# A change to a kernel

A Trainium2 kernel in raw Bass. Each change is traced through the code before it is run; then its result is given, and at the end why.

## The inputs

From the reference program:

~~~python
D_MODEL = 1024
BATCH = 1
SEQ = 256
DEPTH = 2
CHUNK = 64
N_MIXERS = 2
CONV_WIDTH = 31
HGRN_EXPAND = 128
HGRN_HEADS = D_MODEL // HGRN_EXPAND
HEAD_K = HGRN_EXPAND
HEAD_V = D_MODEL // HGRN_HEADS
FFN_DIM = 2816
N_EXPERTS = 8
TOP_K = 2
EXPERT_DIM = 3584
N_EVEN = (DEPTH + 1) // 2
N_ODD = DEPTH // 2
EPS = 1e-6
kernel_name = "hybrid_conformer_hgrn2_moe_trunk"
_drawn_inputs = setup_inputs
def setup_inputs(seed: int = 0) -> dict:
    key = jax.random.key(seed)
    ks = jax.random.split(key, 24)
    d, f32 = D_MODEL, jnp.float32
    def nrm(k, shape, fan_in, scale=1.0):
        return jax.random.normal(k, shape, f32) * (scale * fan_in ** -0.5)
    def gain(k, shape):
        return 1.0 + 0.05 * jax.random.normal(k, shape, f32)
    def bias(k, shape):
        return 0.02 * jax.random.normal(k, shape, f32)
    return {
        "x": jax.random.normal(ks[0], (BATCH, SEQ, d), f32),
        "norm_g": gain(ks[1], (DEPTH, 4, d)),
        "conv_w_in": nrm(ks[2], (N_EVEN, d, 2 * d), d),
        "conv_b_in": bias(ks[3], (N_EVEN, 2 * d)),
        "conv_dw_w": nrm(ks[4], (N_EVEN, CONV_WIDTH, d), CONV_WIDTH),
        "conv_dw_b": bias(ks[5], (N_EVEN, d)),
        "conv_ln_g": gain(ks[6], (N_EVEN, d)),
        "conv_ln_b": bias(ks[7], (N_EVEN, d)),
        "conv_w_out": nrm(ks[8], (N_EVEN, d, d), d),
        "conv_b_out": bias(ks[9], (N_EVEN, d)),
        "hgrn_w_in": nrm(ks[10], (N_ODD, d, 4 * d), d),
        "hgrn_lower_bounds": 0.5 * jax.random.normal(ks[11], (DEPTH, d), f32),
        "hgrn_norm_g": gain(ks[12], (N_ODD, HEAD_V)),
        "hgrn_w_out": nrm(ks[13], (N_ODD, d, d), d),
        "ffn_w_gu": nrm(ks[14], (N_EVEN, d, 2 * FFN_DIM), d),
        "ffn_w_down": nrm(ks[15], (N_EVEN, FFN_DIM, d), FFN_DIM),
        "moe_router": nrm(ks[16], (N_ODD, d, N_EXPERTS), d),
        "moe_w_gu": nrm(ks[17], (N_ODD, N_EXPERTS, d, 2 * EXPERT_DIM), d),
        "moe_w_down": nrm(ks[18], (N_ODD, N_EXPERTS, EXPERT_DIM, d), EXPERT_DIM),
    }
def setup_inputs(seed=0):
    import zlib
    import numpy as np
    out = dict(_drawn_inputs(seed))
    spreads = {}
    factors = {}
    for name, (base, spread) in spreads.items():
        noise = np.random.default_rng([zlib.crc32(name.encode()), seed]).standard_normal(out[name].shape)
        drawn = base * np.exp(spread * noise) if base else spread * noise
        out[name] = __import__('jax').numpy.asarray(drawn.astype(out[name].dtype))
    for name, factor in factors.items():
        out[name] = (out[name] * factor).astype(out[name].dtype)
    return out
~~~

## The kernel

This version passes the check below. Parts that the changes do not touch are left out, as marked.

~~~python
from contextlib import ExitStack
import concourse.bass as bass
from concourse import mybir
F32 = mybir.dt.float32
F32R = mybir.dt.float32r
I32 = mybir.dt.int32
U32 = mybir.dt.uint32
ACT = mybir.ActivationFunctionType
ALU = mybir.AluOpType
AX = mybir.AxisListType
P = 128
EPS = 1e-6
BANK = 512
PIECE = 2048
SCATTER_BANKS = (3, 4, 7, 2)
RAW_RING = 6
SPLIT_RING = 3
def trunk(nc, x, norm_g, conv_w_in, conv_b_in, conv_dw_w, conv_dw_b, conv_ln_g, conv_ln_b,
          conv_w_out, conv_b_out, hgrn_w_in, hgrn_lower_bounds, hgrn_norm_g, hgrn_w_out,
          ffn_w_gu, ffn_w_down, moe_router, moe_w_gu, moe_w_down, out):
    _, S, D = x.shape
    TT = S // P
    KT = D // P
    W = conv_dw_w.shape[1]
    FFN = ffn_w_down.shape[1]
    E = moe_router.shape[2]
    ED = moe_w_down.shape[2]
    HEADS = D // P
    HB = HEADS * TT
    FFN_CHUNK = 256
    FFN_STEPS = FFN // FFN_CHUNK
    MOE_CHUNK = 512
    MOE_STEPS = ED // MOE_CHUNK
    JOBS = 2 * E
    LEVELS = [64, 32, 16, 8, 4, 2, 1]
    assert TT == 2 and KT == 8 and FFN % FFN_CHUNK == 0 and ED % MOE_CHUNK == 0 and FFN_STEPS % 2 == 1
    CONV_IN = 0
    CONV_OUT = CONV_IN + 2 * D * KT * P // (P * PIECE)
    FFN0 = CONV_OUT + D * D // (P * PIECE)
    HGRN_QF = FFN0 + 3 * FFN_STEPS
    HGRN_VG = HGRN_QF + 2 * D * D // (P * PIECE)
    HGRN_OUT = HGRN_VG + 2 * D * D // (P * PIECE)
    MOE = HGRN_OUT + D * D // (P * PIECE)
    EXPERT_PIECES = 6 * MOE_STEPS
    EXPERT_TURNS = EXPERT_PIECES // RAW_RING
    with ExitStack() as ctx:
        def sb(name, shape, dt=F32):
            return ctx.enter_context(nc.sbuf_tensor(name, shape, dt))
        def sem(name):
            return ctx.enter_context(nc.semaphore(name))
# ... lines 51 to 59 left out
        scratch = sb("scratch", [P, 17408])
        cols = sb("cols", [P, 376])
        ident = sb("ident", [P, P])
        ones = sb("ones", [P, P])
        before = sb("before", [P, P])
# ... lines 65 to 95 left out
            def take(cls, n):
                cls.at += n
                assert cls.at <= 17408, cls.at
                return scratch[:, cls.at - n:cls.at]
# ... lines 100 to 136 left out
        level_mask = sb("level_mask", [P, len(LEVELS), P], mybir.dt.uint8)
        prow = s_same[:, 0:3 * P].rearrange("p (a b) -> p a b", a=3)
        psum = ctx.enter_context(nc.psum_tensor("psum", [P, 8, BANK], F32))
        LBD = hgrn_lower_bounds.shape[0]
        NG = 0
        B_IN = NG + 8 * KT
        DW_B = B_IN + 2 * KT
        LN_G = DW_B + KT
        LN_B = LN_G + KT
        LB = LN_B + KT
        ROWS0 = LB + LBD * KT
        TAPS = P
        HALF_W = (W + 1) // 2
        PE_CONV = (3, 5, 7)
        DVE_CONV = (0, 1, 2, 4, 6)
        def tap_col(w, k):
            a, b = divmod(w, HALF_W)
            return TAPS + a * (HALF_W * KT) + b * KT + k
        def group_bank(n):
            return 4 + 2 * (n % 2)
        def norm_no(n, t, pre):
            if n < 0:
                return t
            return TT + 2 * TT * n + (t if n == 3 else 2 * t + pre)
        TURN_BEHIND = (1, 1, 2)
        raw_loaded = [sem(f"raw_loaded{i}") for i in range(RAW_RING)]
        hi_ready = sem("hi_ready")
        lo_ready = sem("lo_ready")
        piece_used = sem("piece_used")
        x_loaded = [sem(f"x_loaded{t}") for t in range(TT)]
        rows_loaded = sem("rows_loaded")
        small_loaded = sem("small_loaded")
        row_loaded = [sem(f"row_loaded{i}") for i in range(2)]
        row_used = [sem(f"row_used{i}") for i in range(2)]
        consts_ready = sem("consts_ready")
        cols_turned = sem("cols_turned")
        cols_ready = sem("cols_ready")
        lb_arg = sem("lb_arg")
        lb_exp = sem("lb_exp")
        dve_step = sem("dve_step")
        act_step = sem("act_step")
        squares_ready = sem("squares_ready")
        gained = sem("gained")
        tile_done = sem("tile_done")
        variance_ready = sem("variance_ready")
        conv_root = sem("conv_root")
        head_root = sem("head_root")
        root_ready = sem("root_ready")
        normed = sem("normed")
        turned = sem("turned")
        turn_hi = sem("turn_hi")
        turn_lo = sem("turn_lo")
        source_ready = sem("source_ready")
        residual_ready = sem("residual_ready")
        glu_sig = sem("glu_sig")
        glu_out = sem("glu_out")
        conv_done = sem("conv_done")
        mean_sum = sem("mean_sum")
        centred = sem("centred")
        conv_squared = sem("conv_squared")
        var_sum = sem("var_sum")
# ... lines 198 to 241 left out
        moe_turned = sem("moe_turned")
        moe_ht_hi = sem("moe_ht_hi")
        moe_ht_lo = sem("moe_ht_lo")
        y_ready = sem("y_ready")
        scattered = sem("scattered")
        acc_added = sem("acc_added")
        moe_done = sem("moe_done")
        out_stored = sem("out_stored")
        block = ctx.enter_context(nc.Block())
        def bank(i, n=1):
            return psum[:, i:i + n, :].rearrange("p b c -> p (b c)")
        @block.sync
        def _(sp):
            def load(p, parts, turns=0):
                if p >= RAW_RING:
                    sp.wait_ge(lo_ready, turns * RAW_RING + (p - RAW_RING + 1))
                for dst, src in parts:
                    sp.dma_start(dst, src).then_inc(raw_loaded[p % RAW_RING], 32 // len(parts))
            def by_channel(p, w, k0, c0, c1=None):
                r = w.rearrange("(k p) n -> p k n", p=P)[:, k0:k0 + 4, :]
                d = raw[:, p % RAW_RING, :].rearrange("p (k n) -> p k n", k=4)
                if c1 is None:
                    return [(d, r[:, :, bass.ds(c0, 512)])]
                return [(d[:, :, 0:256], r[:, :, bass.ds(c0, 256)]), (d[:, :, 256:512], r[:, :, bass.ds(c1, 256)])]
            def by_row(p, w, r0):
                d = raw[:, p % RAW_RING, :].rearrange("p (k n) -> p k n", k=2)
                return [(d, w[bass.ds(r0, 2 * P), :].rearrange("(k p) n -> p k n", p=P))]
            for t in range(TT):
                sp.dma_start(h[:, t, :], x[0, t * P:(t + 1) * P, :]).then_inc(x_loaded[t], 16)
            w = conv_w_in[0]
            order = [(c, kh) for c in range(4) for kh in range(2)]
            pieces = [by_channel(CONV_IN + n, w, 4 * kh, 256 * c, D + 256 * c) for n, (c, kh) in enumerate(order)]
            for p in range(CONV_OUT):
                load(p, pieces[p])
            for n in range(4):
                load(CONV_OUT + n, by_row(CONV_OUT + n, conv_w_out[0], 256 * n))
            gu, dn = ffn_w_gu[0], ffn_w_down[0]
            for kh in range(2):
                load(FFN0 + kh, by_channel(FFN0 + kh, gu, 4 * kh, 0, FFN))
            with sp.Fori(0, FFN_STEPS // 2) as i:
                for j in range(2):
                    p = FFN0 + 2 + 3 * j
                    col = (i * 2 + (1 + j)) * FFN_CHUNK
                    for kh in range(2):
                        load(p + kh, by_channel(p + kh, gu, 4 * kh, col, col + FFN), i)
                    load(p + 2, by_row(p + 2, dn, (i * 2 + j) * FFN_CHUNK), i)
            p = HGRN_QF - 1
            load(p, by_row(p, dn, (FFN_STEPS - 1) * FFN_CHUNK))
            w = hgrn_w_in[0]
            for n, (c, kh) in enumerate(order):
                load(HGRN_QF + n, by_channel(HGRN_QF + n, w, 4 * kh, 256 * c, D + 256 * c))
            for n, (c, kh) in enumerate(order):
                load(HGRN_VG + n, by_channel(HGRN_VG + n, w, 4 * kh, 2 * D + 512 * c))
            for n in range(4):
                load(HGRN_OUT + n, by_row(HGRN_OUT + n, hgrn_w_out[0], 256 * n))
            def expert(e, turns):
                gu, dn = moe_w_gu[0][e, :, :], moe_w_down[0][e, :, :]
                for g in range(2):
                    for kh in range(2):
                        p = MOE + 2 * g + kh
                        load(p, by_channel(p, gu, 4 * kh, g * ED), turns)
                with sp.Fori(1, MOE_STEPS) as c:
                    t = turns + (c - 1)
                    for g in range(2):
                        for kh in range(2):
                            p = MOE + 4 + 2 * g + kh
                            load(p, by_channel(p, gu, 4 * kh, c * MOE_CHUNK + g * ED), t)
                    for n in range(2):
                        p = MOE + 8 + n
                        load(p, by_row(p, dn, (c - 1) * MOE_CHUNK + 256 * n), t)
                for n in range(2):
                    p = MOE + 4 + n
                    load(p, by_row(p, dn, (MOE_STEPS - 1) * MOE_CHUNK + 256 * n), turns + (MOE_STEPS - 1))
            with sp.Fori(0, E) as e:
                expert(e, e * EXPERT_TURNS)
            sp.wait_ge(tables_ready, 1)
            jobs = sp.value_load(jobs_n[0:1, 0:1], min_val=E, max_val=JOBS)
            with sp.If(jobs > E):
                with sp.Fori(0, E) as e:
                    expert(e, (e + E) * EXPERT_TURNS)
            for t in range(TT):
                sp.wait_ge(residual_ready, 3 * TT + t + 1)
                sp.dma_start(out[0, t * P:(t + 1) * P, :], h[:, t, :]).then_inc(out_stored, 16)
            sp.wait_ge(out_stored, TT * 16)
        @block.gpsimd
        def _(pool):
# ... lines 328 to 331 left out
            pool.wait_ge(consts_ready, 2)
            nc.gpsimd.affine_select(out=ident[:], in_=ones[:], compare_op=ALU.is_equal, fill=0.0, base=0,
                                    pattern=[[-1, P]], channel_multiplier=1).then_inc(consts_ready, 1)
            nc.gpsimd.affine_select(out=before[:], in_=ones[:], compare_op=ALU.is_gt, fill=0.0, base=0,
                                    pattern=[[1, P]], channel_multiplier=-1).then_inc(consts_ready, 1)
            def load_row(i, src, n):
                if n:
                    pool.wait_ge(row_used[i], n)
                pool.dma_start(row[:, i, 0:src.shape[-1]], src.partition_broadcast(P)).then_inc(row_loaded[i], 16)
            load_row(0, conv_b_out[0], 0)
            load_row(1, norm_g[0, 1], 0)
            pool.dma_start(router[:], moe_router[0].rearrange("(k p) e -> p k e", p=P)).then_inc(small_loaded, 16)
            load_row(0, hgrn_norm_g[0], 1)
            load_row(1, norm_g[0, 3], 1)
            load_row(1, norm_g[1, 1], 2)
            load_row(0, norm_g[1, 2], 2)
            load_row(1, norm_g[1, 3], 3)
        @block.tensor
        def _(pe):
            mm = nc.tensor.matmul
            def wait_hi(p, turns=0):
                pe.wait_ge(hi_ready, turns * RAW_RING + (p + 1))
            def wait_lo(p, turns=0):
                pe.wait_ge(lo_ready, turns * RAW_RING + (p + 1))
            def turn(n, t, src):
                pe.wait_ge(normed, TT * n + t + 1)
                for k in range(KT):
                    last = nc.tensor.transpose(psum[:, 2 * t + k // 4, (k % 4) * P:(k % 4 + 1) * P],
                                               src[:, t, k * P:(k + 1) * P], ident[:])
                    if k % 4 == 3:
                        last.then_inc(turned, 1)
            def tile_turned(n, t):
                pe.wait_ge(turn_lo, 4 * n + 2 * t + 2)
            def channel_out(p, kh, banks):
                for part, rhss in ((w_hi, (xt_hi, xt_lo)), (w_lo, (xt_hi,))):
                    (wait_hi if part is w_hi else wait_lo)(p)
                    wv = part[:, p % SPLIT_RING, :].rearrange("p (k n) -> p k n", k=4)
                    for kk in range(4):
                        for b in range(4):
                            for rhs in rhss:
                                first = kh == 0 and kk == 0 and b % 2 == 0 and part is w_hi and rhs is xt_hi
                                last = mm(psum[:, banks + b // 2, (b % 2) * S:(b % 2 + 1) * S],
                                          wv[:, kk, b * P:(b + 1) * P], rhs[:, 4 * kh + kk, :],
                                          start=first, stop=kh == 1 and kk == 3 and part is w_lo,
                                          skip_group_check=True)
                last.then_inc(piece_used, 1)
            def token_cols(p, kh, banks, tiles, turns=0, signal=piece_used):
                for part, lhss in ((w_hi, (xt_hi, xt_lo)), (w_lo, (xt_hi,))):
                    (wait_hi if part is w_hi else wait_lo)(p, turns)
                    wv = part[:, p % SPLIT_RING, :].rearrange("p (k n) -> p k n", k=4)
                    for kk in range(4):
                        for t in tiles:
                            for lhs in lhss:
                                last = mm(psum[:, banks[t], :], lhs[:, 4 * kh + kk, t * P:(t + 1) * P], wv[:, kk, :],
                                          start=kh == 0 and kk == 0 and part is w_hi and lhs is xt_hi,
                                          stop=kh == 1 and kk == 3 and part is w_lo)
                if signal is not None:
                    last.then_inc(signal, 1)
            def token_rows(p, operands, banks, tiles, first, final, turns=0, signal=piece_used):
                for part in (w_hi, w_lo):
                    (wait_hi if part is w_hi else wait_lo)(p, turns)
                    wv = part[:, p % SPLIT_RING, :].rearrange("p (k n) -> p k n", k=2)
                    for kk in range(2):
                        for t in tiles:
                            for i, lhs in enumerate(operands(kk, t)[:2 if part is w_hi else 1]):
                                for half in range(2):
                                    last = mm(psum[:, banks + 2 * t + half, :], lhs,
                                              wv[:, kk, half * BANK:(half + 1) * BANK],
                                              start=first and kk == 0 and part is w_hi and i == 0,
                                              stop=final and kk == 1 and part is w_lo)
                if signal is not None:
                    last.then_inc(signal, 1)
            both = tuple(range(TT))
            def last_rows(p0, n0, count):
                for t in both:
                    for n in range(count):
                        done = piece_used if t else (tile_done if n == count - 1 else None)
                        token_rows(p0 + n0 + n, from_xt(2 * (n0 + n)), 4, (t,), False, n == count - 1, signal=done)
            def from_xt(k0):
                return lambda k, t: (xt_hi[:, k0 + k, t * P:(t + 1) * P], xt_lo[:, k0 + k, t * P:(t + 1) * P])
            def conv_taps(i):
                k = PE_CONV[i]
                pe.wait_ge(glu_out, k // 2 + 1)
                for w in range(W):
                    pe.wait_ge(diag_ready, W * i + w + 1)
                    mm(psum[:, 6 + i % 2, 0:S], diag[:, w, :], conv_u[:, k, w:w + S],
                       start=w == 0, stop=w == W - 1).then_inc(diag_used, 1)
            def channel_sum(k):
                if k in PE_CONV:
                    pe.wait_ge(tensor_conv_done, PE_CONV.index(k) + 1)
                else:
                    pe.wait_ge(conv_done, DVE_CONV.index(k) + 1)
                return mm(psum[:, 4, 0:S], ones[:], conv_y[:, k, :], start=k == 0, stop=k == KT - 1)
            pe.wait_ge(consts_ready, 4)
            for t in both:
                turn(0, t, tok)
            pe.wait_ge(rows_loaded, 8 * 16)
            n = (W - HALF_W) * KT
            nc.tensor.transpose(psum[:, 4, 0:ROWS0], prow[0:ROWS0, 0, :], ident[0:ROWS0, 0:ROWS0])
            nc.tensor.transpose(psum[:, 4, P:P + HALF_W * KT], prow[0:HALF_W * KT, 1, :],
                                ident[0:HALF_W * KT, 0:HALF_W * KT])
            nc.tensor.transpose(psum[:, 4, P + HALF_W * KT:P + HALF_W * KT + n], prow[0:n, 2, :],
                                ident[0:n, 0:n]).then_inc(cols_turned, 1)
            for c in range(4):
                if c >= 2:
                    pe.wait_ge(glu_out, c - 1)
                for kh in range(2):
                    if c == 0:
                        tile_turned(0, 1)
                    channel_out(CONV_IN + 2 * c + kh, kh, 2 * (c % 2))
                if c == 2:
                    conv_taps(0)
            conv_taps(1)
            for k in range(4):
                channel_sum(k)
            conv_taps(2)
            for k in range(4, KT):
                last = channel_sum(k)
            last.then_inc(mean_sum, 1)
            for k in range(KT):
                pe.wait_ge(conv_squared, k + 1)
                last = mm(psum[:, 5, 0:S], ones[:], conv_sq[:, k, :], start=k == 0, stop=k == KT - 1)
            last.then_inc(var_sum, 1)
            for n in range(2):
                pe.wait_ge(conv_lo, n + 1)
                token_rows(CONV_OUT + n, from_xt(2 * n), 4, both, n == 0, False)
            pe.wait_ge(conv_lo, 4)
            last_rows(CONV_OUT, 2, 2)
            def ffn_turn(c):
                pe.wait_ge(ffn_hid, c + 1)
                for k in range(2):
                    for t in range(TT):
                        last = nc.tensor.transpose(psum[:, 2, k * S + t * P:k * S + (t + 1) * P],
                                                   hid[:, t * 256 + k * P:t * 256 + (k + 1) * P], ident[:])
                last.then_inc(ffn_turned, 1)
            def ffn_hidden(k, t):
                return ht_hi[:, k * S + t * P:k * S + (t + 1) * P], ht_lo[:, k * S + t * P:k * S + (t + 1) * P]
            def ffn_step(j, c, i, opens=False):
                p = FFN0 + 2 + 3 * j
                pe.wait_ge(ffn_hid, c + 1)
                token_cols(p, 0, (0, 1), both, i)
                ffn_turn(c)
                token_cols(p + 1, 1, (0, 1), both, i)
                pe.wait_ge(ffn_ht_lo, c + 1)
                token_rows(p + 2, ffn_hidden, 4, both, opens, False, i)
# ... lines 477 to 555 left out
            for t in both:
                tile_turned(4, t)
                ops = ((xt_hi, router_hi), (xt_lo, router_hi), (xt_hi, router_lo))
                for i, (a, b) in enumerate(ops):
                    for k in range(KT):
                        last = mm(psum[:, 7, t * E:(t + 1) * E], a[:, k, t * P:(t + 1) * P], b[:, k, :],
                                  start=i == 0 and k == 0, stop=i == 2 and k == KT - 1)
            last.then_inc(logits_done, 1)
            pe.wait_ge(sel_ready, 1)
# ... lines 565 to 571 left out
            def moe_turn(n):
                pe.wait_ge(moe_hid, n + 2)
                for k in range(4):
                    last = nc.tensor.transpose(psum[:, 2, k * P:(k + 1) * P], hid[:, k * P:(k + 1) * P], ident[:])
                last.then_inc(moe_turned, 1)
            def slot_hidden(k0):
                return lambda k, t: (ht_hi[:, (k0 + k) * P:(k0 + k + 1) * P],
                                     ht_lo[:, (k0 + k) * P:(k0 + k + 1) * P])
            def moe_step(n, turns, opens=False):
                pe.wait_ge(moe_silu, n + 1)
                for kh in range(2):
                    token_cols(MOE + 4 + kh, kh, (0,), (0,), turns)
                moe_turn(n)
                for kh in range(2):
                    token_cols(MOE + 6 + kh, kh, (1,), (0,), turns)
                pe.wait_ge(moe_ht_lo, n + 1)
                for kk in range(2):
                    token_rows(MOE + 8 + kk, slot_hidden(2 * kk), 5, (0,), opens and kk == 0, False, turns)
            def gather(j):
                pe.wait_ge(pick_ready, j + 1)
                for k in range(KT):
                    for t in range(TT):
                        last = mm(psum[:, 3 + k // 4, (k % 4) * P:(k % 4 + 1) * P], mx[:, t, k * P:(k + 1) * P],
                                  pick[:, t, :], start=t == 0, stop=t == TT - 1)
                    if k % 4 == 3:
                        last.then_inc(gathered, 1)
            def scatter(j):
                pe.wait_ge(y_ready, j + 1)
                pe.wait_ge(pick_t_ready, j + 1)
                for t in range(TT):
                    for half in range(2):
                        mm(psum[:, SCATTER_BANKS[2 * t + half], :], pick_t[:, t * P:(t + 1) * P],
                           ysb[:, half * BANK:(half + 1) * BANK], start=True, stop=True).then_inc(scattered, 1)
            gather(0)
            with pe.Fori(0, jobs) as j:
# ... lines 607 to 614 left out
                for t in range(TT):
                    last = nc.tensor.transpose(psum[:, 7, t * P:(t + 1) * P], pick[:, t, :], ident[:])
                last.then_inc(pick_turned, 1)
                moe_step(j * MOE_STEPS, turns, True)
# ... lines 619 to 629 left out
        def _(act):
            fn = nc.scalar.activation
            warmed = [0]
            def hi(p, turns=0):
                act.wait_ge(raw_loaded[p % RAW_RING], turns * 32 + 32 * (p // RAW_RING + 1))
                if p >= SPLIT_RING:
                    act.wait_ge(piece_used, turns * RAW_RING + (p - SPLIT_RING + 1))
                fn(w_hi[:, p % SPLIT_RING, :], raw[:, p % RAW_RING, :], ACT.Copy).then_inc(hi_ready, 1)
            def load_table(func):
                fn(warm[:, warmed[0]:warmed[0] + 1], ones[:, 0:1], func)
                warmed[0] += 1
            def squares(t, src):
                fn(junk[:, t * D:(t + 1) * D], src, ACT.Square, accum_out=ssq[:, t:t + 1]).then_inc(squares_ready, 1)
            def row_root(n, t, pre):
                act.wait_ge(squares_ready, norm_no(n, t, pre) + 1)
                fn(root[:, t:t + 1], ssq[:, t:t + 1], ACT.Sqrt, scale=1.0 / D, bias=eps[:]).then_inc(root_ready, 1)
            def norm_roots(n, source, gain=None):
                for t in range(TT):
                    if n == 0:
                        act.wait_ge(source_ready, t + 1)
                    elif n < 3:
                        act.wait_ge(tile_done, n + 1) if t == 0 else used((0, HGRN_QF - 1, MOE - 1)[n])
                    squares(t, source(t))
                    row_root(n, t, 0)
                    if n < 3:
                        if t:
                            turn_hi_part(n + TURN_BEHIND[n], 0, gain)
                        act.wait_ge(residual_ready, TT * n + t + 1)
                        squares(t, h[:, t, :])
                        row_root(n, t, 1)
            def turn_hi_part(n, t, gain):
                for kh in range(2):
                    act.wait_ge(turned, 4 * n + 2 * t + kh + 1)
                    tokens = slice(t * P, (t + 1) * P)
                    if gain is None:
                        fn(xt_hi[:, 4 * kh:4 * kh + 4, tokens], bank(2 * t + kh).rearrange("p (k s) -> p k s", k=4),
                           ACT.Copy).then_inc(turn_hi, 4)
                    else:
                        for k in range(4 * kh, 4 * kh + 4):
                            fn(xt_hi[:, k, tokens], psum[:, 2 * t + kh, (k % 4) * P:(k % 4 + 1) * P], ACT.Copy,
                               scale=cols[:, gain + k:gain + k + 1]).then_inc(turn_hi, 1)
            def used(p):
                act.wait_ge(piece_used, p + 1)
            first_group = [
                (0, B_IN, norm_g.rearrange("l n (k c) -> (l n k) c", c=P)),
                (B_IN, DW_B, conv_b_in.rearrange("l (k c) -> (l k) c", c=P)),
                (DW_B, LN_G, conv_dw_b.rearrange("l (k c) -> (l k) c", c=P)),
                (LN_G, LN_B, conv_ln_g.rearrange("l (k c) -> (l k) c", c=P)),
                (LN_B, LB, conv_ln_b.rearrange("l (k c) -> (l k) c", c=P)),
                (LB, ROWS0, hgrn_lower_bounds.rearrange("l (k c) -> (l k) c", c=P)),
            ]
            for a, b, src in first_group:
                act.dma_start(prow[a:b, 0, :], src).then_inc(rows_loaded, 16)
            taps = conv_dw_w[0].rearrange("w (k c) -> (w k) c", c=P)
            act.dma_start(prow[0:HALF_W * KT, 1, :], taps[0:HALF_W * KT, :]).then_inc(rows_loaded, 16)
            act.dma_start(prow[0:(W - HALF_W) * KT, 2, :], taps[HALF_W * KT:W * KT, :]).then_inc(rows_loaded, 16)
            act.wait_ge(consts_ready, 4)
            load_table(ACT.Sqrt)
            for t in range(TT):
                act.wait_ge(x_loaded[t], 16)
                squares(t, h[:, t, :])
                row_root(-1, t, 1)
            hi(0)
            act.wait_ge(cols_ready, 1)
            for t in range(TT):
                turn_hi_part(0, t, NG)
            for p in range(1, 3):
                hi(p)
            load_table(ACT.Sigmoid)
            def build_diag(i, taps=range(W)):
                for w in taps:
                    if i:
                        act.wait_ge(diag_used, W * (i - 1) + w + 1)
                    col = tap_col(w, PE_CONV[i])
                    fn(diag[:, w, :], ident[:], ACT.Copy, scale=cols[:, col:col + 1]).then_inc(diag_ready, 1)
            def gate_sigmoid(c):
                used(2 * c + 1)
                if c >= 2:
                    act.wait_ge(glu_out, c - 1)
                for b in range(2):
                    k = 2 * c + b
                    fn(conv_sig[:, 2 * (c % 2) + b, :], psum[:, 2 * (c % 2) + 1, b * S:(b + 1) * S], ACT.Sigmoid,
                       bias=cols[:, B_IN + KT + k:B_IN + KT + k + 1]).then_inc(glu_sig, 1)
            def take_conv(i):
                k = PE_CONV[i]
                act.wait_ge(diag_used, W * (i + 1))
                fn(conv_y[:, k, :], psum[:, 6 + i % 2, 0:S], ACT.Identity,
                   bias=cols[:, DW_B + k:DW_B + k + 1]).then_inc(tensor_conv_done, 1)
            hi(3)
            gate_sigmoid(0)
            hi(4)
            build_diag(0, range(0, 8))
            hi(5)
            build_diag(0, range(8, 20))
            gate_sigmoid(1)
            hi(6)
            build_diag(0, range(20, W))
            hi(7)
# ... lines 728 to 744 left out
            for k in range(KT):
                act.wait_ge(conv_scaled, k + 1)
                fn(conv_sq[:, k, :], conv_y[:, k, :], ACT.Silu, scale=cols[:, LN_G + k:LN_G + k + 1],
                   bias=cols[:, LN_B + k:LN_B + k + 1]).then_inc(conv_act, 1)
                if k % 2:
                    act.wait_ge(conv_act, k + 1)
                    fn(xt_hi[:, k - 1:k + 1, :], conv_sq[:, k - 1:k + 1, :], ACT.Copy).then_inc(conv_hi, 1)
            act.wait_ge(lb_arg, 1)
            fn(lb_t[:, 2:4, :], lb_t[:, 0:2, :], ACT.Exp).then_inc(lb_exp, 1)
            hi(CONV_OUT + 3)
            hi(FFN0)
            load_table(ACT.Sqrt)
# ... lines 757 to 760 left out
            def ffn_act(c, p):
                fn(act_sb.rearrange("p (t n) -> p t n", t=TT), psum[:, 0:TT, 0:FFN_CHUNK], ACT.Silu).then_inc(
                    ffn_silu, 1)
            def ffn_round(c):
                act.wait_ge(ffn_turned, c + 1)
                fn(ht_hi[:], bank(2), ACT.Copy).then_inc(ffn_ht_hi, 1)
# ... lines 767 to 801 left out
            def level(n):
                act.wait_ge(level_arg, n)
                fn(lev[n % 2], lev[n % 2], ACT.Exp).then_inc(level_exp, 1)
# ... lines 805 to 839 left out
            def moe_act(n, p, turns):
                act.wait_ge(piece_used, turns * RAW_RING + (p + 1))
                act.wait_ge(moe_hid, n + 1)
                fn(act_sb, bank(0), ACT.Silu).then_inc(moe_silu, 1)
            def moe_round(n):
                act.wait_ge(moe_turned, n + 1)
                fn(ht_hi[:], bank(2), ACT.Copy).then_inc(moe_ht_hi, 1)
            def gather_round(j):
                for b in range(2):
                    act.wait_ge(gathered, j * 2 + b + 1)
                    fn(xt_hi[:, 4 * b:4 * b + 4, 0:P], psum[:, 3 + b, :].rearrange("p (k s) -> p k s", k=4),
                       ACT.Copy).then_inc(xg_hi, 1)
            def take_output(j):
                act.wait_ge(piece_used, j * EXPERT_PIECES + MOE)
                fn(ysb, bank(5, 2), ACT.Copy).then_inc(y_ready, 1)
            def moe_split_step(n, turns, between=None):
                for p in range(4, 8):
                    if p == 6 and between:
                        between()
                    hi(MOE + p, turns)
                moe_round(n)
                moe_act(n + 1, MOE + 5, turns)
                for p in range(8, 10):
                    hi(MOE + p, turns)
# ... lines 864 to 867 left out
                def turned_pick():
                    act.wait_ge(pick_turned, j + 1)
                    fn(pick_t, bank(7)[:, 0:TT * P], ACT.Copy).then_inc(pick_t_ready, 1)
# ... lines 871 to 887 left out
        def _(dve):
            v = nc.vector
            steps = [0]
            def step(ins):
                steps[0] += 1
                ins.then_inc(dve_step, 1)
                dve.wait_ge(dve_step, steps[0])
            def lo(p, turns=0):
                dve.wait_ge(hi_ready, turns * RAW_RING + (p + 1))
                v.tensor_tensor(w_lo[:, p % SPLIT_RING, :], raw[:, p % RAW_RING, :],
                                w_hi[:, p % SPLIT_RING, :].bitcast(F32), ALU.subtract).then_inc(lo_ready, 1)
            def inverse_root(r, va, ro, nw):
                step(v.reciprocal(ro, ro))
                step(v.tensor_tensor(nw, ro, ro, ALU.mult))
                step(v.tensor_tensor(nw, nw, va, ALU.mult))
                step(v.scalar_tensor_tensor(out=r, in0=nw, scalar=-3.0, in1=ro, op0=ALU.add, op1=ALU.mult))
            def row_factor(n, t, pre):
                one = slice(t, t + 1)
                dve.wait_ge(squares_ready, norm_no(n, t, pre) + 1)
                step(v.tensor_scalar(var[:, one], ssq[:, one], 1.0 / D, EPS, ALU.mult, ALU.add))
                dve.wait_ge(root_ready, norm_no(n, t, pre) + 1)
                inverse_root(rstd[:, one], var[:, one], root[:, one], newton[:, 0, one])
            def pre_norm(n, t):
                row_factor(n, t, 1)
                v.tensor_scalar(tok[:, t, :], h[:, t, :], rstd[:, t:t + 1], -0.5, ALU.mult, ALU.mult).then_inc(
                    normed, 1)
            def post_norm(n, t, src):
                dve.wait_ge(row_loaded[1], 16 * (n + 1))
                dve.wait_ge(squares_ready, norm_no(n, t, 0) + 1)
                v.scalar_tensor_tensor(out=tok[:, t, :], in0=src, scalar=-0.5, in1=row[:, 1, :],
                                       op0=ALU.mult, op1=ALU.mult).then_inc(gained, 1)
                row_factor(n, t, 0)
                dve.wait_ge(gained, TT * n + t + 1)
                v.scalar_tensor_tensor(out=h[:, t, :], in0=tok[:, t, :], scalar=rstd[:, t:t + 1],
                                       in1=h[:, t, :], op0=ALU.mult, op1=ALU.add).then_inc(residual_ready, 1)
                if t == TT - 1:
                    v.memset(tick[:], 0.0).then_inc(row_used[1], 1)
                dve.wait_ge(residual_ready, TT * n + t + 1)
            def turn_lo_part(n, t, gain):
                tokens = slice(t * P, (t + 1) * P)
                for kh in range(2):
                    dve.wait_ge(turn_hi, 4 * (4 * n + 2 * t + kh + 1))
                    four = slice(4 * kh, 4 * kh + 4)
                    if gain is None:
                        ins = v.tensor_tensor(xt_lo[:, four, tokens],
                                              bank(2 * t + kh).rearrange("p (k s) -> p k s", k=4),
                                              xt_hi[:, four, tokens].bitcast(F32), ALU.subtract)
                    else:
                        for k in range(4 * kh, 4 * kh + 4):
                            ins = v.scalar_tensor_tensor(
                                out=xt_lo[:, k, tokens], in0=psum[:, 2 * t + kh, (k % 4) * P:(k % 4 + 1) * P],
                                scalar=cols[:, gain + k:gain + k + 1], in1=xt_hi[:, k, tokens].bitcast(F32),
                                op0=ALU.mult, op1=ALU.subtract)
                    ins.then_inc(turn_lo, 1)
            for t in range(TT):
                pre_norm(-1, t)
            dve.wait_ge(cols_turned, 1)
            v.tensor_copy(cols[:, 0:ROWS0], psum[:, 4, 0:ROWS0])
            v.tensor_copy(cols[:, TAPS:TAPS + W * KT], psum[:, 4, P:P + W * KT]).then_inc(cols_ready, 1)
            dve.wait_ge(cols_ready, 1)
            for t in range(TT):
                turn_lo_part(0, t, NG)
            for p in range(3):
                lo(p)
            step(v.memset(conv_u[:, :, 0:W - 1], 0.0))
            UNROLL = 6
            def glu(c):
                for b in range(2):
                    k = 2 * c + b
                    dve.wait_ge(glu_sig, k + 1)
                    ins = v.scalar_tensor_tensor(
                        out=conv_u[:, k, W - 1:], in0=psum[:, 2 * (c % 2), b * S:(b + 1) * S],
                        scalar=cols[:, B_IN + k:B_IN + k + 1], in1=conv_sig[:, 2 * (c % 2) + b, :],
                        op0=ALU.add, op1=ALU.mult)
                ins.then_inc(glu_out, 1)
                dve.wait_ge(glu_out, c + 1)
            def conv_part(i, part):
                k = DVE_CONV[i]
                even, odd = conv_y[:, k, :], conv_sq[:, k, :]
                if part == 0:
                    v.memset(odd, 0.0).then_inc(tap_added, 1)
                    v.tensor_scalar(even, conv_u[:, k, 0:S], cols[:, tap_col(0, k):tap_col(0, k) + 1],
                                    cols[:, DW_B + k:DW_B + k + 1], ALU.mult, ALU.add).then_inc(tap_added, 1)
                with dve.Fori(*((0, 3), (3, 5))[part]) as turn:
                    for u in range(UNROLL):
                        acc_buf = even if u % 2 else odd
                        dve.wait_ge(tap_added, turn * UNROLL + ((W + 1) * i + 1 + u))
                        v.scalar_tensor_tensor(
                            out=acc_buf, in0=conv_u[:, k, bass.ds(turn * UNROLL + (1 + u), S)],
                            scalar=cols[:, bass.ds(turn * (UNROLL * KT) + (TAPS + KT * (1 + u) + k), 1)],
                            in1=acc_buf, op0=ALU.mult, op1=ALU.add).then_inc(tap_added, 1)
                if part:
                    dve.wait_ge(tap_added, (W + 1) * (i + 1))
# ... lines 981 to 998 left out
            for i in (3, 4):
                for part in range(2):
                    conv_part(i, part)
            lo(CONV_OUT + 1)
            dve.wait_ge(mean_sum, 1)
            step(v.tensor_scalar(conv_mean, psum[:, 4, 0:S], 1.0 / D, None, ALU.mult))
            for k in range(KT):
                v.tensor_tensor(conv_y[:, k, :], conv_y[:, k, :], conv_mean, ALU.subtract).then_inc(centred, 1)
            lo(CONV_OUT + 2)
            dve.wait_ge(var_sum, 1)
            v.tensor_scalar(conv_var, psum[:, 5, 0:S], 1.0 / D, EPS, ALU.mult, ALU.add).then_inc(variance_ready, 1)
# ... lines 1010 to 1014 left out
            for n in range(4):
                dve.wait_ge(conv_hi, n + 1)
                pair = slice(2 * n, 2 * n + 2)
                v.tensor_tensor(xt_lo[:, pair, :], conv_sq[:, pair, :], xt_hi[:, pair, :].bitcast(F32),
                                ALU.subtract).then_inc(conv_lo, 1)
            b0, b1 = cols[:, LB:LB + KT], cols[:, LB + KT:LB + 2 * KT]
            step(v.tensor_tensor(lb_t[:, 4, :], b0, b1, ALU.max))
            v.tensor_tensor(lb_t[:, 0, :], b0, lb_t[:, 4, :], ALU.subtract)
# ... lines 1023 to 1034 left out
            for i, length in enumerate(LEVELS):
                step(v.tensor_scalar(mask_f, xor_f, float(length), None, ALU.is_ge))
                step(v.scalar_tensor_tensor(out=level_mask[:, i, :], in0=xor_f, scalar=float(2 * length),
                                            in1=mask_f, op0=ALU.is_lt, op1=ALU.mult))
            lo(CONV_OUT + 3)
            lo(FFN0)
            dve.wait_ge(row_loaded[0], 16)
            def add_bias(t):
                dve.wait_ge(tile_done, 1) if t == 0 else dve.wait_ge(piece_used, CONV_OUT + 4)
                v.tensor_tensor(biased[:, t, :], bank(4 + 2 * t, 2), row[:, 0, :], ALU.add).then_inc(source_ready, 1)
                dve.wait_ge(source_ready, t + 1)
# ... lines 1046 to 1048 left out
            v.memset(tick[:], 0.0).then_inc(row_used[0], 1)
            pre_norm(0, 0)
            post_norm(0, 1, biased[:, 1, :])
            turn_lo_part(1, 0, NG + 2 * KT)
            pre_norm(0, 1)
            lo(FFN0 + 1)
            turn_lo_part(1, 1, NG + 2 * KT)
            def ffn_mult(c):
                dve.wait_ge(ffn_silu, c + 1)
                v.tensor_tensor(hid.rearrange("p (t n) -> p t n", t=TT), psum[:, 0:TT, FFN_CHUNK:2 * FFN_CHUNK],
                                act_sb.rearrange("p (t n) -> p t n", t=TT), ALU.mult).then_inc(ffn_hid, 1)
            def ffn_rest(c):
                dve.wait_ge(ffn_ht_hi, c + 1)
                v.tensor_tensor(ht_lo[:], bank(2), ht_hi[:].bitcast(F32), ALU.subtract).then_inc(ffn_ht_lo, 1)
# ... lines 1063 to 1076 left out
            for t in range(TT):
                post_norm(1, t, bank(4 + 2 * t, 2))
                if t:
                    turn_lo_part(2, 0, NG + 4 * KT)
                pre_norm(1, t)
            turn_lo_part(2, 1, NG + 4 * KT)
            lo(HGRN_QF + 2)
# ... lines 1084 to 1106 left out
            def halves(buf, n):
                length = P if n == len(LEVELS) + 1 else LEVELS[n - 1]
                w = buf.rearrange("p (x two l) -> p x two l", two=2, l=length)
                return w[:, :, 0, :], w[:, :, 1, :], length
            def level_diff(n):
                if n > 2:
                    dve.wait_ge(level_scores, n - 1)
                left, right, length = halves(lev[n % 2], n)
                g_left, g_right, _ = halves(hg, n)
                end = g_left[:, :, length - 1:length].to_broadcast([P, HEADS * S // (2 * length), length])
                v.tensor_tensor(left, end, g_left, ALU.subtract)
                if n == len(LEVELS) + 1:
                    v.tensor_copy(right, g_right).then_inc(level_arg, 1)
                else:
                    v.tensor_tensor(right, g_right, end, ALU.subtract).then_inc(level_arg, 1)
            def level_mult(n):
                dve.wait_ge(level_exp, n)
                left, right, _ = halves(lev[n % 2], n)
                v.tensor_tensor(left, left, halves(hk, n)[0], ALU.mult)
                v.tensor_tensor(right, right, halves(hq, n)[1], ALU.mult).then_inc(level_factors, 1)
            def level_take(n):
# ... lines 1128 to 1131 left out
                if n == 0:
                    v.tensor_tensor(by_pair, bank(4, 4).rearrange("p (b t) -> p b t", b=HB),
                                    ident[:].rearrange("p (a t) -> p a t", a=1).to_broadcast([P, HB, P]),
                                    ALU.mult).then_inc(level_taken, 1)
                elif n == len(LEVELS) + 1:
                    v.tensor_copy(s_cross, bank(group_bank(n), 2)).then_inc(level_taken, 1)
                else:
# ... lines 1139 to 1142 left out
                    mask = level_mask[:, n - 1:n, :].rearrange(right, two=2, l=length)[:, :, :, 1, :]
                    src = bank(group_bank(n), 2).rearrange("p (b x l) -> p b x l", b=HB, l=length)
                    v.copy_predicated(dst, mask.to_broadcast([P, HB, blocks, length]), src).then_inc(level_taken, 1)
            level_diff(1)
            lo(HGRN_VG + 2)
# ... lines 1148 to 1236 left out
            def moe_mult(n, p, turns):
                dve.wait_ge(moe_silu, n + 1)
                dve.wait_ge(piece_used, turns * RAW_RING + (p + 1))
                v.tensor_tensor(hid, bank(1), act_sb, ALU.mult).then_inc(moe_hid, 1)
            def moe_rest(n):
                dve.wait_ge(moe_ht_hi, n + 1)
                v.tensor_tensor(ht_lo[:], bank(2), ht_hi[:].bitcast(F32), ALU.subtract).then_inc(moe_ht_lo, 1)
            def make_pick(j):
                for t in range(TT):
                    ins = v.tensor_scalar(pick[:, t, :], slot_id[:], slot_of[:, t, bass.ds(j, 1)], None, ALU.is_equal)
                ins.then_inc(pick_ready, 1)
            def gather_rest(j):
                for b in range(2):
                    dve.wait_ge(xg_hi, j * 2 + b + 1)
                    v.tensor_tensor(xt_lo[:, 4 * b:4 * b + 4, 0:P],
                                    psum[:, 3 + b, :].rearrange("p (k s) -> p k s", k=4),
                                    xt_hi[:, 4 * b:4 * b + 4, 0:P].bitcast(F32), ALU.subtract).then_inc(xg_lo, 1)
            def add_output(j):
                for t in range(TT):
                    for half in range(2):
                        i = 2 * t + half
                        dve.wait_ge(scattered, j * 4 + i + 1)
                        dve.wait_ge(acc_added, j * 4 + 1)
                        part = acc[:, t, half * BANK:(half + 1) * BANK]
                        v.scalar_tensor_tensor(out=part, in0=bank(SCATTER_BANKS[i]),
                                               scalar=gate_of[:, t, bass.ds(j, 1)], in1=part,
                                               op0=ALU.mult, op1=ALU.add).then_inc(acc_added, 1)
            def moe_rest_step(n, turns, before_up=None, before_down=None):
                for p in range(4, 8):
                    if p == 6 and before_up:
                        before_up()
                    lo(MOE + p, turns)
                moe_rest(n)
                if before_down:
                    before_down()
                for p in range(8, 10):
                    lo(MOE + p, turns)
                moe_mult(n + 1, MOE + 7, turns)
# ... lines 1275 to 1279 left out
                def next_pick():
                    dve.wait_ge(pick_turned, j + 1)
                    make_pick(j + 1)
# ... lines 1283 to 1297 left out
_INS = ["x", "norm_g", "conv_w_in", "conv_b_in", "conv_dw_w", "conv_dw_b", "conv_ln_g", "conv_ln_b", "conv_w_out",
        "conv_b_out", "hgrn_w_in", "hgrn_lower_bounds", "hgrn_norm_g", "hgrn_w_out", "ffn_w_gu", "ffn_w_down",
        "moe_router", "moe_w_gu", "moe_w_down"]
def kernel(**inputs):
# ... lines 1302 to 1306 left out
    for name in _INS:
        a = np.ascontiguousarray(inputs[name])
        arrays[f"in_{name}"] = a
        args.append(nc.dram_tensor(f"in_{name}", a.shape, mybir.dt.from_np(a.dtype), kind="ExternalInput").ap())
    out = nc.dram_tensor("out", inputs["x"].shape, F32, kind="ExternalOutput").ap()
# ... lines 1312 to 1315 left out
~~~

## The check

Each version is built for the chip and then run in the instruction-level simulator with its race detector on. The run must end, and the outputs must be finite and agree with the reference within bounds. A version can fail by a data race, a semaphore race, a deadlock, NaN or inf, wrong values, a read of memory that it has not written, or a refusal by the build. The simulator fills memory that was never written with NaN and refuses most reads of bytes that still belong to an earlier tile. The race detector takes semaphore waits and drains, with what follows from them, as order. Queue order serves between TensorE's matmuls and transposes, except in the row-tile case below; on another engine it does not order a compute instruction's write after an earlier compute instruction's read, whatever the distance. It also counts as data races, when nothing orders them, two engines on one PSUM bank and 32-partition quadrant, reads included; two matmuls from different row tiles of one tiling mode into one bank and quadrant; and two Pool instructions in which different Q7 cores both read or both write the same 16 partitions, the cores being counted from each operand's start partition. A wait on an engine's compute instruction covers its earlier compute instructions. Most reads of SBUF or PSUM bytes last written under another tensor's name are refused, padding included.

## Change 1, to the kernel above

~~~diff
--- before.py
+++ after.py
@@ -164,7 +164,10 @@
         lo_ready = sem("lo_ready")
         piece_used = sem("piece_used")
         x_loaded = [sem(f"x_loaded{t}") for t in range(TT)]
+        gains_loaded = sem("gains_loaded")
         rows_loaded = sem("rows_loaded")
+        gains_turned = sem("gains_turned")
+        gains_ready = sem("gains_ready")
         small_loaded = sem("small_loaded")
         row_loaded = [sem(f"row_loaded{i}") for i in range(2)]
         row_used = [sem(f"row_used{i}") for i in range(2)]
@@ -268,10 +271,25 @@
                 return [(d, w[bass.ds(r0, 2 * P), :].rearrange("(k p) n -> p k n", p=P))]
             for t in range(TT):
                 sp.dma_start(h[:, t, :], x[0, t * P:(t + 1) * P, :]).then_inc(x_loaded[t], 16)
+                if t == 0:
+                    sp.dma_start(prow[0:B_IN, 0, :], norm_g.rearrange("l n (k c) -> (l n k) c", c=P)).then_inc(
+                        gains_loaded, 16)
             w = conv_w_in[0]
             order = [(c, kh) for c in range(4) for kh in range(2)]
             pieces = [by_channel(CONV_IN + n, w, 4 * kh, 256 * c, D + 256 * c) for n, (c, kh) in enumerate(order)]
-            for p in range(CONV_OUT):
+            load(0, pieces[0])
+            for a, b, src in (
+                (B_IN, DW_B, conv_b_in.rearrange("l (k c) -> (l k) c", c=P)),
+                (DW_B, LN_G, conv_dw_b.rearrange("l (k c) -> (l k) c", c=P)),
+                (LN_G, LN_B, conv_ln_g.rearrange("l (k c) -> (l k) c", c=P)),
+                (LN_B, LB, conv_ln_b.rearrange("l (k c) -> (l k) c", c=P)),
+                (LB, ROWS0, hgrn_lower_bounds.rearrange("l (k c) -> (l k) c", c=P)),
+            ):
+                sp.dma_start(prow[a:b, 0, :], src).then_inc(rows_loaded, 16)
+            taps = conv_dw_w[0].rearrange("w (k c) -> (w k) c", c=P)
+            sp.dma_start(prow[0:HALF_W * KT, 1, :], taps[0:HALF_W * KT, :]).then_inc(rows_loaded, 16)
+            sp.dma_start(prow[0:(W - HALF_W) * KT, 2, :], taps[HALF_W * KT:W * KT, :]).then_inc(rows_loaded, 16)
+            for p in range(1, CONV_OUT):
                 load(p, pieces[p])
             for n in range(4):
                 load(CONV_OUT + n, by_row(CONV_OUT + n, conv_w_out[0], 256 * n))
@@ -423,15 +441,19 @@
                     pe.wait_ge(conv_done, DVE_CONV.index(k) + 1)
                 return mm(psum[:, 4, 0:S], ones[:], conv_y[:, k, :], start=k == 0, stop=k == KT - 1)
             pe.wait_ge(consts_ready, 4)
+            pe.wait_ge(gains_loaded, 16)
+            nc.tensor.transpose(psum[:, 4, 0:B_IN], prow[0:B_IN, 0, :], ident[0:B_IN, 0:B_IN]).then_inc(
+                gains_turned, 1)
             for t in both:
                 turn(0, t, tok)
-            pe.wait_ge(rows_loaded, 8 * 16)
-            n = (W - HALF_W) * KT
-            nc.tensor.transpose(psum[:, 4, 0:ROWS0], prow[0:ROWS0, 0, :], ident[0:ROWS0, 0:ROWS0])
-            nc.tensor.transpose(psum[:, 4, P:P + HALF_W * KT], prow[0:HALF_W * KT, 1, :],
-                                ident[0:HALF_W * KT, 0:HALF_W * KT])
-            nc.tensor.transpose(psum[:, 4, P + HALF_W * KT:P + HALF_W * KT + n], prow[0:n, 2, :],
-                                ident[0:n, 0:n]).then_inc(cols_turned, 1)
+            def turn_rows():
+                pe.wait_ge(rows_loaded, 7 * 16)
+                n = (W - HALF_W) * KT
+                nc.tensor.transpose(psum[:, 5, 0:ROWS0], prow[0:ROWS0, 0, :], ident[0:ROWS0, 0:ROWS0])
+                nc.tensor.transpose(psum[:, 5, P:P + HALF_W * KT], prow[0:HALF_W * KT, 1, :],
+                                    ident[0:HALF_W * KT, 0:HALF_W * KT])
+                nc.tensor.transpose(psum[:, 5, P + HALF_W * KT:P + HALF_W * KT + n], prow[0:n, 2, :],
+                                    ident[0:n, 0:n]).then_inc(cols_turned, 1)
             for c in range(4):
                 if c >= 2:
                     pe.wait_ge(glu_out, c - 1)
@@ -439,6 +461,8 @@
                     if c == 0:
                         tile_turned(0, 1)
                     channel_out(CONV_IN + 2 * c + kh, kh, 2 * (c % 2))
+                    if c == 0 and kh == 0:
+                        turn_rows()
                 if c == 2:
                     conv_taps(0)
             conv_taps(1)
@@ -670,19 +694,6 @@
                                scale=cols[:, gain + k:gain + k + 1]).then_inc(turn_hi, 1)
             def used(p):
                 act.wait_ge(piece_used, p + 1)
-            first_group = [
-                (0, B_IN, norm_g.rearrange("l n (k c) -> (l n k) c", c=P)),
-                (B_IN, DW_B, conv_b_in.rearrange("l (k c) -> (l k) c", c=P)),
-                (DW_B, LN_G, conv_dw_b.rearrange("l (k c) -> (l k) c", c=P)),
-                (LN_G, LN_B, conv_ln_g.rearrange("l (k c) -> (l k) c", c=P)),
-                (LN_B, LB, conv_ln_b.rearrange("l (k c) -> (l k) c", c=P)),
-                (LB, ROWS0, hgrn_lower_bounds.rearrange("l (k c) -> (l k) c", c=P)),
-            ]
-            for a, b, src in first_group:
-                act.dma_start(prow[a:b, 0, :], src).then_inc(rows_loaded, 16)
-            taps = conv_dw_w[0].rearrange("w (k c) -> (w k) c", c=P)
-            act.dma_start(prow[0:HALF_W * KT, 1, :], taps[0:HALF_W * KT, :]).then_inc(rows_loaded, 16)
-            act.dma_start(prow[0:(W - HALF_W) * KT, 2, :], taps[HALF_W * KT:W * KT, :]).then_inc(rows_loaded, 16)
             act.wait_ge(consts_ready, 4)
             load_table(ACT.Sqrt)
             for t in range(TT):
@@ -690,11 +701,12 @@
                 squares(t, h[:, t, :])
                 row_root(-1, t, 1)
             hi(0)
-            act.wait_ge(cols_ready, 1)
+            act.wait_ge(gains_ready, 1)
             for t in range(TT):
                 turn_hi_part(0, t, NG)
             for p in range(1, 3):
                 hi(p)
+            act.wait_ge(cols_ready, 1)
             load_table(ACT.Sigmoid)
             def build_diag(i, taps=range(W)):
                 for w in taps:
@@ -939,14 +951,17 @@
                                 scalar=cols[:, gain + k:gain + k + 1], in1=xt_hi[:, k, tokens].bitcast(F32),
                                 op0=ALU.mult, op1=ALU.subtract)
                     ins.then_inc(turn_lo, 1)
-            for t in range(TT):
-                pre_norm(-1, t)
+            pre_norm(-1, 0)
+            dve.wait_ge(gains_turned, 1)
+            v.tensor_copy(cols[:, 0:B_IN], psum[:, 4, 0:B_IN]).then_inc(gains_ready, 1)
+            pre_norm(-1, 1)
+            dve.wait_ge(gains_ready, 1)
+            for t in range(TT):
+                turn_lo_part(0, t, NG)
             dve.wait_ge(cols_turned, 1)
-            v.tensor_copy(cols[:, 0:ROWS0], psum[:, 4, 0:ROWS0])
-            v.tensor_copy(cols[:, TAPS:TAPS + W * KT], psum[:, 4, P:P + W * KT]).then_inc(cols_ready, 1)
+            v.tensor_copy(cols[:, B_IN:ROWS0], psum[:, 5, B_IN:ROWS0])
+            v.tensor_copy(cols[:, TAPS:TAPS + W * KT], psum[:, 5, P:P + W * KT]).then_inc(cols_ready, 1)
             dve.wait_ge(cols_ready, 1)
-            for t in range(TT):
-                turn_lo_part(0, t, NG)
             for p in range(3):
                 lo(p)
             step(v.memset(conv_u[:, :, 0:W - 1], 0.0))
~~~

### Trace

Step 1. The hunks in order.
- Semaphores: `gains_loaded`, `gains_turned` and `gains_ready` are added.
- SP: the norm-gain rows load into `prow[0:B_IN, 0, :]` after the first `x` tile (`gains_loaded`). After `load(0, ...)`, five row groups and two tap blocks load with `rows_loaded`, then pieces 1 to 7.
- PE setup: a gain transpose into bank 4 (`gains_turned`) precedes `turn(0, t, tok)`. The row and tap transposes move to bank 5 inside `turn_rows()`, with a wait of 7*16.
- PE loop: `turn_rows()` is called after the `channel_out` of c == 0, kh == 0.
- ACT: the eight row DMAs are removed. `gains_ready` gates `turn_hi_part(0, ...)`, and the `cols_ready` wait moves below `hi(1)` and `hi(2)`.
- DVE: the gain copy goes between the two `pre_norm` calls. `turn_lo_part(0, ...)` goes ahead of the `cols_turned` wait, and the remaining cols copies read bank 5. `lo(0..2)` stays last.

Step 2. Sizes. With KT = 8, DEPTH = 2 and W = 31: B_IN = 64, DW_B = 80, LN_G = 88, LN_B = 96, LB = 104, ROWS0 = 120, TAPS = 128, HALF_W = 16. The taps fill 128 rows of plane 1 and 120 rows of plane 2. In bank 5 they fill columns 128 to 375, below 512. `cols` ends at 128 + 248 = 376, its declared width. `ident[0:64, 0:64]` matches a 64-row input, whose output is [128, 64]. The shapes fit.

Step 3. Are the load counts right? `rows_loaded` receives five group DMAs and two tap DMAs, so 7*16 = 112 is the full total and no partial count satisfies it. `gains_loaded` has one DMA and a wait for 16. The combined transpose reads `prow[0:120, 0, :]`. Rows 0 to 63 come from the gain DMA, which PE has already waited for, and rows 64 to 119 come under `rows_loaded`. Every byte read is written under `prow` first. These DMAs issue from SP without any wait in front: `load(0, ...)` has p < RAW_RING, so its `lo_ready` wait is skipped. Data arrival cannot be blocked here.

Step 4. Does the gain path run? PE waits `consts_ready` 4 and `gains_loaded` 16, transposes into bank 4 and gives `gains_turned` = 1. DVE does `pre_norm(-1, 0)`, which needs only ACT's squares and root for tile 0, then `dve.wait_ge(gains_turned, 1)`, then copies `cols[:, 0:64]` and gives `gains_ready` = 1. ACT's `row_root(-1, 1, 1)` depends on `x_loaded[1]` and not on DVE, and `hi(0)` needs only `raw_loaded[0]` = 32. No cycle stands here.

Step 5. Are bank 4 and the gain columns ordered? PE writes columns 0 to 63 of bank 4, and DVE reads them after `gains_turned`. The following PE transposes of `turn` go to banks 0 to 3. ACT reads `cols[:, NG + k]` after `gains_ready` 1, and DVE's own `turn_lo_part` follows `dve.wait_ge(gains_ready, 1)`. The later copy writes columns 64 to 119, disjoint from the gains. The read-after-write waits close this.

Step 6. The activation and remainder of the turned tiles. PE's `turn(0, 0, tok)` needs `normed` 1 and `turn(0, 1, tok)` needs `normed` 2; both come from the `pre_norm` calls. ACT rounds each half bank after `turned` 1 to 4 and raises `turn_hi` by 4 in all per half (1 per k). DVE waits for 4, 8, 12 and 16, so it reads a bank only after ACT has finished with it. `turn_lo` ends at 4, and `tile_turned(0, 1)` waits for `4 * 0 + 2 * 1 + 2` = 4. PE therefore passes this wait and enters the first `channel_out`.

Step 7. Can the first `channel_out(CONV_IN, 0, 0)` finish? It walks two parts: `((w_hi, (xt_hi, xt_lo)), (w_lo, (xt_hi,)))`. For the first, `wait_hi(0)` needs `hi_ready` >= 1, which ACT's `hi(0)` gives. For the second, `wait_lo(0)` is `pe.wait_ge(lo_ready, 1)`. The producer of `lo_ready` is DVE's `lo(p)`, first executed in `for p in range(3): lo(p)`.

Step 8. Where does DVE stand then? Its new order after `turn_lo_part(0, 0)` and `turn_lo_part(0, 1)` is `dve.wait_ge(cols_turned, 1)`, two copies, `dve.wait_ge(cols_ready, 1)`, and only then `lo(0)`. The only printed increment of `cols_turned` is the last transpose of `turn_rows()`, on PE. The new line `if c == 0 and kh == 0: turn_rows()` stands after the `channel_out` call of step 7. PE must thus see `lo_ready` = 1 before it issues the transposes.

Step 9. Could `lo_ready` reach 1 from elsewhere? `lo_ready` starts at 0, and the DVE code from `pre_norm(-1, 0)` to `lo(0)` is printed in full, with no earlier `lo`. Other engines only wait on it (`load` on SP, `wait_lo` on PE). Could `cols_turned` come some other way? The old increment in the setup part was deleted, and `turn_rows` is called once. The cycle is complete: PE at `wait_ge(lo_ready, 1)` with `cols_turned` = 0; DVE at `wait_ge(cols_turned, 1)` with `lo_ready` = 0. The Trainium skill's hang guide names such an unsatisfiable set of waits as a usual cause of a kernel hang.

Step 10. The other engines in that state. ACT passes `turn_hi_part` and runs `hi(1)` and `hi(2)`, since p < SPLIT_RING skips the `piece_used` wait. It then stops at `act.wait_ge(cols_ready, 1)`, whose increment is behind DVE's `cols_turned` wait. SP loads pieces 1 to 5 and stops at piece 6 on `lo_ready` >= 1. Neither can release PE or DVE. No schedule avoids this, because each engine's sequencer meets its waits in program order.

Step 11. Remaining places. Bank 5 is written by `turn_rows` and read by DVE before `cols_ready`; its next printed user is the `var_sum` matmul, far behind. Banks 0 and 1, which hold the open accumulation of `channel_out`, differ from bank 5, so their `has_written` bits are untouched by the transposes. The removed ACT DMAs had no waits of their own, and the `cols_ready` wait still precedes every printed bias or diagonal use of columns from 64 on. The operands are ordinary: PE reads SBUF and writes PSUM, and DVE copies fp32 from PSUM to SBUF. Nothing here fails before the cycle.

Step 12. Weighing. The accesses reached before the stall are ordered by the lines in steps 3 to 6. The circular wait between PE's low-part wait for piece 0 and DVE's `cols_turned` wait is certain on every schedule and is met at the first weight piece. The forecast is that the run stops in a deadlock, with no output stored.

Verdict before the run: it deadlocks (chance of passing: 2 in 100).

### Result

The version deadlocked.

~~~text
DeadlockException: Deadlock detected!
simulate(): machine quiescent with 43 timeline(s) still parked — deadlock:
  core 0 I-3277: parked on SemWait { wait: SyncWait { sync_type: semaphore, id: 122, ant_name: Some("cols_ready"), wait_mode: sem_ge_imm, wait_value: Some(1), wait_reg: None }, receive_overhead_ns: 8 }
  core 0 I-4084: parked on SemWait { wait: SyncWait { sync_type: semaphore, id: 121, ant_name: Some("cols_turned"), wait_mode: sem_ge_imm, wait_value: Some(1), wait_reg: None }, receive_overhead_ns: 7 }
  core 0 I-543: parked on SemWait { wait: SyncWait { sync_type: semaphore, id: 118, ant_name: Some("row_used0"), wait_mode: sem_ge_imm, wait_value: Some(1), wait_reg: None }, receive_overhead_ns: 8 }
  core 0 I-610: parked on SemWait { wait: SyncWait { sync_type: semaphore, id: 107, ant_name: Some("lo_ready"), wait_mode: sem_ge_imm, wait_value: Some(1), wait_reg: None }, receive_overhead_ns: 29 }
[cut]
~~~

## Trying a fix

Steps 7 to 9 found this. In the cut message, I-610 waits for `lo_ready` 1, I-4084 for `cols_turned` 1 and I-3277 for `cols_ready` 1. The repair has to run `lo(0)` before DVE waits for `cols_turned`; `turn_rows()` keeps its late place.

~~~diff
--- before.py
+++ after.py
@@ -959,9 +959,10 @@
             for t in range(TT):
                 turn_lo_part(0, t, NG)
+            lo(0)
             dve.wait_ge(cols_turned, 1)
             v.tensor_copy(cols[:, B_IN:ROWS0], psum[:, 5, B_IN:ROWS0])
             v.tensor_copy(cols[:, TAPS:TAPS + W * KT], psum[:, 5, P:P + W * KT]).then_inc(cols_ready, 1)
             dve.wait_ge(cols_ready, 1)
-            for p in range(3):
+            for p in range(1, 3):
                 lo(p)
             step(v.memset(conv_u[:, :, 0:W - 1], 0.0))
~~~

`lo(0)` needs only `hi_ready` 1, which ACT's `hi(0)` gives before any wait on DVE's copies. PE then finishes piece 0 and reaches `turn_rows()`, which releases `cols_turned` and `cols_ready`. The `lo_ready` order and total stay the same. The remaining risk is the left-out memory layout: `xt_hi` and `xt_lo` are now written before the rows in `prow` are read, which would matter if they shared bytes. That is unlikely, so a pass is expected. Chance of passing: 90 in 100.

The patched version passed the check.

The run confirms that the circular wait is gone and that no fault behind it shows in the check; the patched version was not run on a chip. The patch cures the fault and gives up nothing of the change: PE turns the rows only after it has `lo_ready` 1, so `lo(0)` delays no copy that could start earlier. The forecast's "That is unlikely" about shared bytes was a guess at left-out lines.

## Why change 1 failed

The deciding rule is this: an engine meets its waits in its own program order, so an increment placed behind a wait cannot feed what that wait needs. Before the change, PE issued the transposes that raise `cols_turned` ahead of the first `channel_out`, so they needed no `lo_ready`.

A chip would hang as well (not run). The Trainium skill's page on debugging hangs lists an unsatisfiable set of semaphore waits as a cause.

The trace in hindsight. The forecast was right. Steps 7 to 9 decided it and hold. Step 10 named ACT's park at `cols_ready`, which the message shows; its SP stop at piece 6 recounts as 6 - 6 + 1 = 1.

Step 6 is false in "rounds each half bank": the gain is `NG`, not `None`, so the four slices `psum[:, 2 * t + kh, (k % 4) * P:(k % 4 + 1) * P]` of one `kh`, 128 columns each, make a whole bank of 512. Its counts of 4 per `kh` and of `turn_lo` 4 hold.

The clean verdict of steps 3 to 5 and 11 on the new loads, bank 4 and bank 5 agrees with the patched version, which keeps those lines.

To carry over. When a block that raises a semaphore is moved behind a call with waits of its own, list those waits and check that no increment they need stands, on the consumer engine or through another engine, behind a wait for the moved block.
